# A change to a kernel

A Trainium2 kernel in Tile. Each change is traced through the code before it is run; then its result is given, and at the end why.

## The inputs

From the reference program:

~~~python
D_MODEL = 1024
BATCH = 1
SEQ = 1024
DEPTH = 2
GRID_W = 64
CTX_LEN = 256
HEAD_DIM = 64
ROPE_THETA = 10000.0
EPS = 1e-6
ATTN_SCALE = HEAD_DIM ** -0.5
Q_BLOCK = 128
ATT_WIDTH = D_MODEL // 2
ATT_HEADS = ATT_WIDTH // HEAD_DIM
ATT_KV_HEADS = ATT_HEADS // 4
ATT_GROUP = ATT_HEADS // ATT_KV_HEADS
ATT_KV_WIDTH = ATT_KV_HEADS * HEAD_DIM
POOL_WINDOWS = (2, 4, 8, 16)
POOL_WIDTH = D_MODEL // 4
POOL_GROUP_DIM = POOL_WIDTH // len(POOL_WINDOWS)
NA_WIDTH = D_MODEL // 4
NA_HEADS = NA_WIDTH // HEAD_DIM
NA_KH_MAX = 8
NA_KW = 16
MIX_WIDTH = ATT_WIDTH + POOL_WIDTH + NA_WIDTH
IN_SPLITS = (ATT_WIDTH, ATT_KV_WIDTH, ATT_KV_WIDTH, ATT_WIDTH,
             POOL_WIDTH, POOL_WIDTH,
             NA_WIDTH, NA_WIDTH, NA_WIDTH, NA_WIDTH)
IN_OFFSETS = tuple(int(o) for o in np.cumsum((0,) + IN_SPLITS))
IN_WIDTH = IN_OFFSETS[-1]
SPLIT_POINTS = IN_OFFSETS[1:-1]
kernel_name = "hybrid_parallel_heads_diffusion_block"
_drawn_inputs = setup_inputs
def setup_inputs(seed: int = 0) -> dict:
    key = jax.random.key(seed)
    ks = jax.random.split(key, 16)
    f32 = jnp.float32
    n = lambda k, shape: jax.random.normal(k, shape, f32)
    return {
        "x": n(ks[0], (BATCH, SEQ, D_MODEL)),
        "c": n(ks[1], (BATCH, D_MODEL)),
        "ctx": n(ks[2], (BATCH, CTX_LEN, D_MODEL)),
        "c_ctx": n(ks[3], (D_MODEL,)),
        "norm_gain": 1.0 + 0.02 * n(ks[4], (DEPTH, D_MODEL)),
        "w_mod": 0.5 * D_MODEL ** -0.5 * n(ks[5], (DEPTH, D_MODEL, 3 * D_MODEL)),
        "b_mod": 0.02 * n(ks[6], (DEPTH, 3 * D_MODEL)),
        "w_in": D_MODEL ** -0.5 * n(ks[7], (DEPTH, D_MODEL, IN_WIDTH)),
        "att_q_gain": 1.0 + 0.02 * n(ks[8], (DEPTH, HEAD_DIM)),
        "att_k_gain": 1.0 + 0.02 * n(ks[9], (DEPTH, HEAD_DIM)),
        "pool_w": POOL_GROUP_DIM ** -0.5 * n(ks[10], (DEPTH, len(POOL_WINDOWS), POOL_GROUP_DIM, POOL_GROUP_DIM)),
        "pool_scale": 1.0 + 0.02 * n(ks[11], (DEPTH, POOL_WIDTH)),
        "na_q_gain": 1.0 + 0.02 * n(ks[12], (DEPTH, HEAD_DIM)),
        "na_k_gain": 1.0 + 0.02 * n(ks[13], (DEPTH, HEAD_DIM)),
        "na_rpb": 0.1 * n(ks[14], (DEPTH, NA_HEADS, 2 * NA_KH_MAX - 1, 2 * NA_KW - 1)),
        "w_out": MIX_WIDTH ** -0.5 * n(ks[15], (DEPTH, MIX_WIDTH, D_MODEL)),
    }
def setup_inputs(seed=0):
    import zlib
    import numpy as np
    out = dict(_drawn_inputs(seed))
    spreads = {}
    factors = {'ctx': 5.203,
     'norm_gain': 8.0,
     'b_mod': 4.77,
     'att_q_gain': 8.0,
     'att_k_gain': 8.0,
     'pool_scale': 8.0,
     'na_q_gain': 8.0,
     'na_k_gain': 8.0,
     'na_rpb': 28.187}
    for name, (base, spread) in spreads.items():
        noise = np.random.default_rng([zlib.crc32(name.encode()), seed]).standard_normal(out[name].shape)
        drawn = base * np.exp(spread * noise) if base else spread * noise
        out[name] = __import__('jax').numpy.asarray(drawn.astype(out[name].dtype))
    for name, factor in factors.items():
        out[name] = (out[name] * factor).astype(out[name].dtype)
    return out
~~~

## The kernel

This version passes the check below. Parts that the changes do not touch are left out, as marked.

~~~python
from contextlib import ExitStack
import concourse.bass as bass
import concourse.tile as tile
from concourse import mybir
from concourse._compat import with_exitstack
F32 = mybir.dt.float32
F32R = mybir.dt.float32r
BF16 = mybir.dt.bfloat16
AF = mybir.ActivationFunctionType
ALU = mybir.AluOpType
AX = mybir.AxisListType
PSUM = bass.MemoryType.PSUM
DRAM = bass.MemoryType.DRAM
P = 128
D = 1024
SEQ = 1024
CTX = 256
NT = SEQ + CTX
DEPTH = 2
KT = D // P
NTL = SEQ // P
NTT = NT // P
HD = 64
EPS = 1e-6
FAR = 1e30
PB = 7
QB = 6
GA_AHEAD = 8
C_AQ, C_AK, C_AG, C_BZ, C_NQ, C_NV, C_NG = 0, 512, 768, 1280, 1792, 2304, 2560
POOL_W = (2, 4, 8, 16)
RPB_PAD = 64
RPB_H = 15 * 31
RPB_S = 2 * RPB_PAD + DEPTH * 4 * RPB_H
def na_keys(j):
    if j < 2:
        return 0, 4, 6 - 2 * j
    if j < 6:
        return j - 2, 5, None
    return 4, 4, 14 - 2 * j
# ... lines 40 to 42 left out
    def __init__(self):
        self.q = []
    def later(self, k, fn):
        self.q.append((k, fn))
    def tick(self):
        due = [fn for k, fn in self.q if k <= 0]
        self.q = [(k - 1, fn) for k, fn in self.q if k > 0]
        for fn in due:
            fn()
    def flush(self):
        while self.q:
            self.tick()
# ... lines 55 to 62 left out
):
    nc = tc.nc
    PE, ACT, DVE, POOL, SP = nc.tensor, nc.scalar, nc.vector, nc.gpsimd, nc.sync
    def pool(name, bufs=1, space=None, side=None):
        kw = {}
        if space is not None:
            kw["space"] = space
        if space is not DRAM:
            kw["reuse_waits"] = "tile"
        if side is not None:
            kw["side"] = side
        return tc.tile_pool(name=name, bufs=bufs, **kw)
# ... lines 75 to 80 left out
    ps_b = [pss.tile([P, 512], F32, name=f"ps_b{i}") for i in range(3)]
    ps_c = pss.tile([P, 512], F32, name="ps_c")
# ... lines 83 to 85 left out
    def use_banks(kind):
        wide.px.close()
        wp_ = wide.px.enter_context(pool(f"psw{wide.b}_{wide.n}", 1, PSUM))
        n, w = (4, 512) if kind == "one" else (2, 1024)
        wide.t = [wp_.tile([P, w], F32, name=f"ps_w{i}") for i in range(n)]
    def ps_wide(name):
        wide.n += 1
        return wide.t[wide.n % len(wide.t)]
    ps_pair = ps_bank = ps_wide
    def ps_one(name):
        wide.b += 1
        return ps_b[wide.b % 3]
    def ps_acc(name):
        return ps_c
    def dt_(shape, name, dt=F32):
        return dram.tile(shape, dt, name=name)
# ... lines 102 to 112 left out
    ident = const.tile([P, P], F32, name="ident")
    SP.dma_start(out=ident, in_=k_ident)
    ones = const.tile([P, 64], F32, name="ones")
    DVE.memset(ones, 1.0)
    onec = const.tile([P, 1], F32, name="onec")
    DVE.memset(onec, 1.0)
    cmask = const.tile([P, 64], F32, name="cmask")
    SP.dma_start(out=cmask, in_=k_mask)
    edge = const.tile([P, 2, 16], F32, name="edge")
    gcol = const.tile([P, 4, DEPTH], F32, name="gcol")
    def load_gains():
        for i, g in enumerate((na_k_gain, att_k_gain, att_q_gain, na_q_gain)):
            for hf in range(2):
                SP.dma_start(out=gcol[hf * 64:(hf + 1) * 64, i, :], in_=g.rearrange("l d -> d l"))
        for i, v in ((2, 0.125), (3, -0.125)):
            DVE.tensor_scalar(out=gcol[:, i], in0=gcol[:, i], scalar1=v, scalar2=None, op0=ALU.mult)
    hh = const.tile([P, KT, NT], F32R, name="hh")
    hl = const.tile([P, KT, NT], F32R, name="hl")
    cvec = const.tile([P, KT, 2], F32, name="cvec")
    acol = const.tile([P, DEPTH, 2, KT], F32, name="acol")
    bcol = const.tile([P, DEPTH, 2, KT], F32, name="bcol")
    nbcol = const.tile([P, DEPTH, 2, KT], F32, name="nbcol")
    def rsqrt(v, n, tag):
        t = small.tile([P, n], F32, tag=tag + "t", name="rs_t")
        y = small.tile([P, n], F32, tag=tag + "y", name="rs_y")
        a = small.tile([P, n], F32, tag=tag + "a", name="rs_a")
        ACT.activation(out=t, in_=v, func=AF.Ln)
        ACT.activation(out=y, in_=t, func=AF.Exp, scale=-0.5)
        DVE.tensor_tensor(out=a, in0=y, in1=y, op=ALU.mult)
        DVE.scalar_tensor_tensor(out=a, in0=a, scalar=-0.5, in1=v, op0=ALU.mult, op1=ALU.mult)
        DVE.scalar_tensor_tensor(out=y, in0=a, scalar=1.5, in1=y, op0=ALU.add, op1=ALU.mult)
        return y
    def sigmoid(dst, src):
        ACT.activation(out=dst, in_=src, func=AF.Exp, scale=-1.0)
        ACT.activation(out=dst, in_=dst, func=AF.Ln, bias=onec)
        ACT.activation(out=dst, in_=dst, func=AF.Exp, scale=-1.0)
    def mod_part(l, c0, wpool, wbufs):
        st = _Env()
        def step(k):
            if k == 0:
                st.b = wpool.tile([P, 256], F32, name="bmod")
# ... lines 154 to 158 left out
            for i in range(k, k + 2):
                ts.append(wpool.tile([P, D], F32, name="wmod", bufs=wbufs))
# ... lines 161 to 165 left out
            if k == KT - 2:
                m = wpool.tile([P, 256], F32, name="msb")
# ... lines 168 to 172 left out
    def mod_cols(l):
        g = small.tile([P, KT], F32, tag="gcol", name="gcol")
        SP.dma_start(out=g, in_=norm_gain[l].rearrange("(k p) -> p k", p=P))
        for v in range(2):
            SP.dma_start(out=bcol[:, l, v, :], in_=modd[l][v, 0:D].rearrange("(k p) -> p k", p=P))
            s = small.tile([P, KT], F32, tag="scol", name="scol")
            SP.dma_start(out=s, in_=modd[l][v, D:2 * D].rearrange("(k p) -> p k", p=P))
            DVE.scalar_tensor_tensor(out=acol[:, l, v, :], in0=s, scalar=1.0, in1=g, op0=ALU.add, op1=ALU.mult)
            DVE.tensor_scalar(out=nbcol[:, l, v, :], in0=bcol[:, l, v, :], scalar1=-1.0, scalar2=None, op0=ALU.mult)
    def rows3(t):
        return t.rearrange("p (k c) -> p k c", c=P)
    def h_norm(n, hp=None):
        ss = small.tile([P, 4], F32, tag="lnss", name="lnss")
        xts, outs = [], []
        def add(xt):
            o = rows3(hp.tile([P, D], F32, name="xn", bufs=4)) if hp else hl[:, :, NTL * P:(NTL + 1) * P]
            i = len(xts)
            xts.append(xt)
            outs.append(o if hp else xt)
            ACT.activation(out=o, in_=xt, func=AF.Square, accum_out=ss[:, i:i + 1])
        def done():
            vv = small.tile([P, 4], F32, tag="lnv", name="lnv")
            DVE.tensor_scalar(out=vv[:, :n], in0=ss[:, :n], scalar1=1.0 / D, scalar2=EPS, op0=ALU.mult, op1=ALU.add)
            y = rsqrt(vv[:, :n], n, "ln")
            for i, xt in enumerate(xts):
                DVE.tensor_scalar(out=outs[i], in0=xt, scalar1=y[:, i:i + 1], scalar2=None, op0=ALU.mult)
            return outs
        return add, done
    def h_norm_all(xts):
        add, done = h_norm(len(xts))
        for xt in xts:
            add(xt)
        return done()
    def h_steps(l, t0, xns, hp, tname="htmp"):
        n = len(xns)
        v = 0 if t0 < NTL else 1
        w = n * P
        def step(k):
            ps = ps_one("ps_ht")
            for i in range(n):
                PE.transpose(ps[:, i * P:(i + 1) * P], xns[i][:, k, :], ident)
            a, b, nb = acol[:, l, v, k:k + 1], bcol[:, l, v, k:k + 1], nbcol[:, l, v, k:k + 1]
            dst = hh[:, k, t0 * P:t0 * P + w]
            ACT.activation(out=dst, in_=ps[:, :w], func=AF.Identity, scale=a, bias=b)
            tmp = hp.tile([P, 512], F32, name=tname, bufs=2)
            POOL.tensor_scalar(out=tmp[:, :w], in0=dst.bitcast(F32), scalar1=1.0, scalar2=nb, op0=ALU.mult, op1=ALU.add)
            DVE.scalar_tensor_tensor(out=hl[:, k, t0 * P:t0 * P + w], in0=ps[:, :w], scalar=a, in1=tmp[:, :w],
                                     op0=ALU.mult, op1=ALU.subtract)
        return [lambda k=k: step(k) for k in range(KT)]
    def x_rows(t):
        return x[0, t * P:(t + 1) * P, :] if t < NTL else ctx_in[0, (t - NTL) * P:(t - NTL + 1) * P, :]
    def split_w(pair, raw, cols):
        ACT.activation(out=pair[0][:, cols], in_=raw, func=AF.Copy)
        DVE.tensor_tensor(out=pair[1][:, cols], in0=raw, in1=pair[0][:, cols].bitcast(F32), op=ALU.subtract)
    CHUNKS = ((0, 4), (4, 4), (8, 2))
    wst = ExitStack()
    wp = wst.enter_context(pool("wp0", side="right"))
    pmx = ExitStack()
    pm = pmx.enter_context(pool("pm", side="right"))
    stx = ExitStack()
    stg = stx.enter_context(pool("stg"))
    todo = []
    def load_x(t0, n, tiles):
        for i, xt in enumerate(tiles):
            SP.dma_start(out=xt, in_=rows3(x_rows(t0 + i)))
        return tiles
    x0 = load_x(0, 4, [rows3(pm.tile([P, D], F32, name="xt", bufs=8)) for _ in range(4)])
    vrow = pm.tile([40, P], F32, name="vrow")
    for r, v in ((0, c[0]), (8, c_ctx), (16, norm_gain[0]), (24, b_mod[0, 0:2 * D])):
        v = v.rearrange("(k p) -> k p", p=P)
        SP.dma_start(out=vrow[r:r + v.shape[0]], in_=v)
    sel = pm.tile([P, 2], F32, name="sel")
    SP.dma_start(out=sel, in_=k_sel)
    def mod_load(j):
        blk = stg.tile([P, KT, 256], F32, name="wmod", bufs=4)
        for i in range(2):
            SP.dma_start(out=blk[:, :, i * P:(i + 1) * P],
                         in_=w_mod[0, :, i * D + j * P:i * D + (j + 1) * P].rearrange("(k p) c -> p k c", p=P))
        return blk
    def mod_rows(blk):
        ps = ps_acc("ps_mod")
        for k in range(KT):
            g = k % 4 * 32
            PE.matmul(ps[g:g + 32, 0:256], csel[:, k, :], blk[:, k, :], start=(k < 4), stop=(k >= 4))
        m = pm.tile([P, 256], F32, name="mrows", bufs=2)
        ACT.activation(out=m, in_=ps[:, 0:256], func=AF.Copy)
        return m
    def mod_set(j, m):
        ps = ps_one("ps_sel")
        for i in range(2):
            PE.matmul(ps[:, 2 * i:2 * i + 2], m[:, i * P:(i + 1) * P], sel, start=True, stop=True)
        DVE.tensor_scalar(out=acol[:, 0, :, j], in0=ps[:, 2:4], scalar1=vcol[:, 32 + j:33 + j], scalar2=vcol[:, 16 + j:17 + j],
                          op0=ALU.add, op1=ALU.mult)
        DVE.tensor_scalar(out=bcol[:, 0, :, j], in0=ps[:, 0:2], scalar1=vcol[:, 24 + j:25 + j], scalar2=None, op0=ALU.add)
        DVE.tensor_scalar(out=nbcol[:, 0, :, j], in0=bcol[:, 0, :, j], scalar1=-1.0, scalar2=None, op0=ALU.mult)
    blocks = [mod_load(0)]
    ps = ps_one("ps_v")
    PE.transpose(ps[:, 0:40], vrow, ident[0:40, 0:40])
    vcol = pm.tile([P, 40], F32, name="vcol")
    DVE.tensor_copy(vcol, ps[:, 0:40])
    DVE.tensor_scalar(out=vcol[:, 32:40], in0=vcol[:, 32:40], scalar1=1.0, scalar2=None, op0=ALU.add)
    csig = pm.tile([P, 16], F32, name="csig")
    sigmoid(csig, vcol[:, 0:16])
    for v in range(2):
        DVE.tensor_tensor(out=cvec[:, :, v], in0=vcol[:, v * KT:(v + 1) * KT], in1=csig[:, v * KT:(v + 1) * KT], op=ALU.mult)
    csel = pm.tile([P, KT, 32], F32, name="csel")
    DVE.memset(csel, 0.0)
    DVE.tensor_copy(csel[:, :, 0:2], cvec)
    first_h = h_steps(0, 0, h_norm_all(x0), wp, "sig")
    def emit_bias(kz):
        z = kz.tile([64, RPB_PAD], F32, name="rpbz")
        DVE.memset(z, 0.0)
        SP.dma_start(out=rpbd[:, 0:RPB_PAD], in_=z)
        SP.dma_start(out=rpbd[:, RPB_S - RPB_PAD:], in_=z)
        SP.dma_start(out=rpbd[:, RPB_PAD:RPB_S - RPB_PAD],
                     in_=na_rpb.rearrange("l h a b -> (l h a b)").unsqueeze(0).to_broadcast([64, DEPTH * 4 * RPB_H]))
    def head(src, h, kind, cols):
        return src[h // 2, kind, h % 2 * 64:(h % 2 + 1) * 64, cols]
    def load_parts(t, src, h, cols, top=0):
        for kind in range(2):
            i = kind ^ top
            SP.dma_start(out=t[i * 64:(i + 1) * 64].bitcast(F32), in_=head(src, h, kind, cols))
    for l in range(DEPTH):
        last = l == DEPTH - 1
        ntq = NTL if last else NTT
        chunks = ((0, 512), (512, 512)) if last else ((0, 512), (512, 512), (1024, 256))
        lag = _Lag()
        env = _Env()
        left, right = ("right", "left") if l else ("left", "right")
        if l:
            wst = ExitStack()
            wp = wst.enter_context(pool(f"wp{l}", side=right))
        else:
            use_banks("one")
        def fill(n=1):
            for _ in range(n):
                if todo:
                    todo.pop(0)()
        def load_w_tile(cols, k):
            wh = wp.tile([P, 512], F32R, name="wh", bufs=9)
            wl = wp.tile([P, 512], F32R, name="wl", bufs=9)
            raw = wp.tile([P, 512], F32, name="wraw", bufs=4)
            o = 0
            for c0, w in cols:
                SP.dma_start(out=raw[:, o:o + w], in_=w_in[l, k * P:(k + 1) * P, c0:c0 + w])
                o += w
            split_w((wh, wl), raw[:, :o], slice(0, o))
            return wh, wl
        def load_w(cols):
            return [load_w_tile(cols, k) for k in range(KT)]
        def proj_tok(W, t, n, off=0):
            ps = ps_bank("ps_tok")
            ts_ = slice(t * P, (t + 1) * P)
            for k in range(KT):
                wh, wl = W[k]
                a, b = hh[:, k, ts_], hl[:, k, ts_]
                PE.matmul(ps[:, :n], a, wh[:, off:off + n], start=(k == 0), stop=False)
                PE.matmul(ps[:, :n], a, wl[:, off:off + n], start=False, stop=False)
                PE.matmul(ps[:, :n], b, wh[:, off:off + n], start=False, stop=(k == KT - 1))
            return ps
        def feat_step(ps, W, k, f, t0, n):
            wh, wl = W[k]
            fs, ts_ = slice(f * P, (f + 1) * P), slice(t0, t0 + n)
            PE.matmul(ps[:, :n], wh[:, fs], hh[:, k, ts_], start=(k == 0), stop=False)
            PE.matmul(ps[:, :n], wh[:, fs], hl[:, k, ts_], start=False, stop=False)
            PE.matmul(ps[:, :n], wl[:, fs], hh[:, k, ts_], start=False, stop=(k == KT - 1))
        def proj_feat(W, f, t0, n, bank=None):
            ps = (bank or ps_bank)("ps_feat")
            for k in range(KT):
                feat_step(ps, W, k, f, t0, n)
            return ps
        def silu_to(dst, ps, n, s=None):
            s = s or wp.tile([P, 512], F32, name="sig", bufs=2)
            sigmoid(s[:, :n], ps)
            DVE.tensor_tensor(out=dst, in0=ps, in1=s[:, :n], op=ALU.mult)
        ntok = SEQ if last else NT
        L = ntok + (24 if last else 32)
        streams = [(0, 8, SEQ)] + ([] if last else [(SEQ, 24 + SEQ, CTX)])
        def pool_mix(f):
            z = zt[:, f]
            sa = pb.tile([P, NT + 32], F32, name="sa", tag="sa")
            sb = pb.tile([P, NT + 32], F32, name="sb", tag="sb")
            pl = pb.tile([P, NT], F32, name="pl")
            cur, nxt, wid = z, sa, 1
            for g in range(2 * f + 2):
                n = L - 2 * wid + 1
                POOL.tensor_tensor(out=nxt[:, :n], in0=cur[:, :n], in1=cur[:, wid:wid + n], op=ALU.add)
                wid *= 2
                cur, nxt = nxt, (sb if nxt is sa else sa)
                if g >= 2 * f:
                    r = slice((g - 2 * f) * 64, (g - 2 * f + 1) * 64)
                    for d0, o, nn in streams:
                        lo = o - wid // 2
                        for e, i in ((0, lo), (8, lo + nn - 8)):
                            POOL.tensor_tensor(out=cur[r, i:i + 8], in0=cur[r, i:i + 8], in1=edge[r, f, e:e + 8], op=ALU.mult)
                        DVE.scalar_tensor_tensor(out=pl[r, d0:d0 + nn], in0=cur[r, lo:lo + nn], scalar=1.0 / wid,
                                                 in1=z[r, o:o + nn], op0=ALU.mult, op1=ALU.subtract)
            return pl
        def pool_out(f, pl):
            wbd = pb.tile([P, P], F32, name="wbd", bufs=2)
            DVE.memset(wbd, 0.0)
            for i in range(2):
                SP.dma_start(out=wbd[i * 64:(i + 1) * 64, i * 64:(i + 1) * 64], in_=pool_w[l, 2 * f + i])
            psc = pb.tile([P, 1], F32, name="psc", bufs=2)
            SP.dma_start(out=psc, in_=pool_scale[l, f * P:(f + 1) * P].unsqueeze(1))
            for t0, n in chunks:
                ps = ps_one("ps_pb")
                PE.matmul(ps[:, :n], wbd, pl[:, t0:t0 + n], start=True, stop=True)
                DVE.scalar_tensor_tensor(out=ub[:, f, t0:t0 + n], in0=ps[:, :n], scalar=psc, in1=ub[:, f, t0:t0 + n],
                                         op0=ALU.mult, op1=ALU.mult)
                SP.dma_start(out=upd[f, :, t0:t0 + n], in_=ub[:, f, t0:t0 + n])
        def pool_in(f, t0, n, ps):
            if f < 2:
                o = t0 + (8 if t0 < SEQ else 24)
                ACT.activation(out=zt[:, f, o:o + n], in_=ps[:, :n], func=AF.Copy)
            else:
                silu_to(ub[:, f - 2, t0:t0 + n], ps[:, :n], n)
        if l:
            W = early_w + [load_w_tile([(C_BZ, 512)], k) for k in range(2, KT)]
            banks = []
            for i in range(2):
                pr = ps_pair("ps_feat")
                banks += [pr[:, 0:512], pr[:, 512:1024]]
            for i in range(2):
                for k in range(2):
                    for f in (2 * i, 2 * i + 1):
                        feat_step(banks[f], W, k, f, 0, 512)
            for k in range(2, KT):
                for f in range(4):
                    feat_step(banks[f], W, k, f, 0, 512)
                if k > 3:
                    fill(2)
            oprx.close()
            prex.close()
            W[:2] = [load_w_tile([(C_BZ, 512)], k) for k in range(2)]
        else:
            W = []
            banks = [ps_bank("ps_feat") for _ in range(4)]
            rows = None
            x1 = [rows3(pm.tile([P, D], F32, name="xt", bufs=8)) for _ in range(4)]
            for j in range(KT + 4):
                if j < KT:
                    W.append(load_w_tile([(C_BZ, 512)], j))
                    if j + 1 < KT:
                        blocks.append(mod_load(j + 1))
                    if 2 <= j < 6:
                        load_x(2 + j, 1, x1[j - 2:j - 1])
                    nxt = mod_rows(blocks[j])
                if 1 <= j <= KT:
                    mod_set(j - 1, rows)
                    first_h[j - 1]()
                if j == 4:
                    add1, done1 = h_norm(4)
                if 4 <= j < 8:
                    add1(x1[j - 4])
                if j == 7:
                    todo += h_steps(0, 4, done1(), wp, "sig")
                if j == KT:
                    SP.dma_start(out=edge, in_=k_edge)
                    x2 = load_x(NTL, 2, [rows3(pm.tile([P, D], F32, name="xt", bufs=8)) for _ in range(2)])
                if j == KT + 2:
                    todo += h_steps(0, NTL, h_norm_all(x2), wp, "sig")
                rows = nxt
                if j > KT:
                    fill(2)
                if 3 <= j < KT + 3:
                    for f in range(4):
                        feat_step(banks[f], W, j - 3, f, 0, 512)
            stx.close()
        lay = ExitStack()
        lp = lay.enter_context(pool(f"lay{l}", side=left))
        if l:
            av = lp.tile([P, NTT, 128], F32, name="av")
        nv = lp.tile([P, NTT, 256], F32, name="nv")
        if not l:
            av = lp.tile([P, NTT, 128], F32, name="av")
        pbx = ExitStack()
        pb = pbx.enter_context(pool(f"pb{l}", side=left))
        env.pb = pb
        zt = pb.tile([P, 2, NT + 32], F32, name="zt")
        ub = pb.tile([P, 2, NT], F32, name="ub")
        DVE.memset(zt[:, :, 0:8], 0.0)
        DVE.memset(zt[:, :, 8 + SEQ:24 + SEQ], 0.0)
        if not last:
            DVE.memset(zt[:, :, 24 + NT:32 + NT], 0.0)
        for f in range(2):
            pool_in(f, 0, 512, banks[f])
        fill(2)
        for f in range(2, 4):
            pool_in(f, 0, 512, banks[f])
        for t0, n in chunks[1:2]:
            for f in range(4):
                pool_in(f, t0, n, proj_feat(W, f, t0, n, ps_one if l or f == 3 else None))
                fill(3)
        for t0, n in chunks[2:]:
            banks = [ps_bank("ps_feat") for _ in range(4)]
            for k in range(KT):
                for f in range(4):
                    feat_step(banks[f], W, k, f, t0, n)
            for f in range(4):
                pool_in(f, t0, n, banks[f])
        if l:
            use_banks("one")
        if l == 0:
            pmx.close()
            modp = pmx.enter_context(pool("modp", side="right"))
            todo += mod_part(0, 2 * D, modp, 3)
            for c0 in (0, D, 2 * D):
                todo += mod_part(1, c0, modp, 3)
            todo.append(lambda: mod_cols(1))
        pb = pbx.enter_context(pool(f"pc{l}", side=left))
        if l == 0:
            emit_bias(pb)
        pl = pool_mix(0)
        W = load_w([(C_NG, 256)])
        if l == 0:
            load_gains()
        for t in range(ntq):
            ps = proj_tok(W, t, 256)
            g = wp.tile([P, 512], F32, name="gate", bufs=2)
            silu_to(g[:, :256], ps[:, :256], 256)
            SP.dma_start(out=ngd[t], in_=g[:, :256])
            fill()
            if t == 3:
                pool_out(0, pl)
                pl = pool_mix(1)
        pool_out(1, pl)
        pbx.close()
        W = load_w([(C_AK, 256), (C_NV, 256)])
        ipx = ExitStack()
        def open_ip():
            env.ip = ipx.enter_context(pool(f"ip{l}", side=left))
            ip = env.ip
            cs, sn = [ip.tile([P, NTL, 64], F32, name=n) for n in ("cos", "sin")]
            SP.dma_start(out=cs, in_=k_cos)
            SP.dma_start(out=sn, in_=k_sin)
            env.tabs = {}
            for nm, gain in (("k", att_k_gain), ("q", att_q_gain)):
                g = ip.tile([P, 64], F32, name="g" + nm)
                SP.dma_start(out=g, in_=gain[l].unsqueeze(0).to_broadcast([P, 64]))
                if nm == "q":
                    POOL.tensor_scalar(out=g, in0=g, scalar1=0.125, scalar2=0.0, op0=ALU.mult, op1=ALU.add)
                ct = ip.tile([P, NTL, 64], F32, name="ct" + nm)
                st = ip.tile([P, NTL, 64], F32, name="st" + nm)
                POOL.tensor_tensor(out=ct, in0=cs, in1=g.unsqueeze(1).to_broadcast([P, NTL, 64]), op=ALU.mult)
                gv = g.rearrange("p (a h i) -> p a h i", a=2, h=2)
                nv_ = sn.rearrange("p t (a h i) -> p t a h i", a=2, h=2)
                sv = st.rearrange("p t (a h i) -> p t a h i", a=2, h=2)
                for a in range(2):
                    for hf in range(2):
                        POOL.tensor_tensor(out=sv[:, :, a, hf, :], in0=nv_[:, :, a, hf, :],
                                           in1=gv[:, a, 1 - hf, :].unsqueeze(1).to_broadcast([P, NTL, 16]), op=ALU.mult)
                env.tabs[nm] = (ct, st)
            env.gc = {nm: gcol[:, i, l:l + 1] for i, nm in enumerate(("nk", "ak", "aq", "nq"))}
        def qk_norm(ps, nh, t, rope):
            ip = env.ip
            w = nh * 64
            sq = ip.tile([P, 512], F32, name="sq", bufs=2)
            ACT.activation(out=sq[:, :w], in_=ps, func=AF.Square)
            ss = small.tile([P, 8], F32, tag="qss", name="qss")
            DVE.reduce_sum(out=ss[:, :nh], in_=sq[:, :w].rearrange("p (h d) -> p h d", d=64), axis=AX.X)
            v = small.tile([P, 8], F32, tag="qv", name="qv")
            DVE.tensor_scalar(out=v[:, :nh], in0=ss[:, :nh], scalar1=1.0 / HD, scalar2=EPS, op0=ALU.mult, op1=ALU.add)
            y = rsqrt(v[:, :nh], nh, "qk")
            xn = ip.tile([P, 512], F32, name="qkn", bufs=3)
            DVE.tensor_tensor(out=xn[:, :w].rearrange("p (h d) -> p h d", d=64),
                              in0=ps.rearrange("p (h d) -> p h d", d=64),
                              in1=y.unsqueeze(2).to_broadcast([P, nh, 64]), op=ALU.mult)
            if rope is None:
                return xn
            ct, st = env.tabs[rope]
            r = ip.tile([P, 512], F32, name="qkr", bufs=3)
            r2 = ip.tile([P, 512], F32, name="qkr2", bufs=1)
            POOL.tensor_tensor(out=r[:, :w].rearrange("p (h d) -> p h d", d=64),
                               in0=xn[:, :w].rearrange("p (h d) -> p h d", d=64),
                               in1=ct[:, t, :].unsqueeze(1).to_broadcast([P, nh, 64]), op=ALU.mult)
            xv = xn[:, :w].rearrange("p (h a f i) -> p h a f i", h=nh, a=2, f=2)
            rv = r2[:, :w].rearrange("p (h a f i) -> p h a f i", h=nh, a=2, f=2)
            sv = st[:, t, :].rearrange("p (a f i) -> p a f i", a=2, f=2)
            for a in range(2):
                for hf in range(2):
                    POOL.tensor_tensor(out=rv[:, :, a, hf, :], in0=xv[:, :, a, 1 - hf, :],
                                       in1=sv[:, a, hf, :].unsqueeze(1).to_broadcast([P, nh, 16]), op=ALU.mult)
            POOL.tensor_tensor(out=r[:, :w], in0=r[:, :w], in1=r2[:, :w], op=ALU.add)
            return r
        def qk_store(xr, np_, t, gain, dst):
            ps = ps_one("ps_qk").rearrange("p (a b) -> p a b", a=4)
            for i in range(np_):
                PE.transpose(ps[:, i, :], xr[:, i * P:(i + 1) * P], ident)
            hi = env.ip.tile([P, 4, P], F32R, name="qkhi", bufs=3)
            lo = env.ip.tile([P, 4, P], F32R, name="qklo", bufs=3)
            ts_ = slice(t * P, (t + 1) * P)
            if gain is None:
                ACT.activation(out=hi[:, :np_], in_=ps[:, :np_], func=AF.Copy)
                DVE.tensor_tensor(out=lo[:, :np_], in0=ps[:, :np_], in1=hi[:, :np_].bitcast(F32), op=ALU.subtract)
            else:
                ACT.activation(out=hi[:, :np_], in_=ps[:, :np_], func=AF.Identity, scale=gain)
                DVE.scalar_tensor_tensor(out=lo[:, :np_], in0=ps[:, :np_], scalar=gain, in1=hi[:, :np_].bitcast(F32),
                                         op0=ALU.mult, op1=ALU.subtract)
            for kind, part in enumerate((lo, hi)):
                SP.dma_start(out=dst[:, kind, :, ts_].rearrange("i p t -> p i t"), in_=part[:, :np_].bitcast(F32))
        open_ip()
        for t in list(range(NTL, NTT)) + list(range(NTL)):
            ps = proj_tok(W, t, 512)
            ACT.activation(out=av[:, t, :], in_=ps[:, 128:256], func=AF.Copy)
            ACT.activation(out=nv[:, t, :], in_=ps[:, 256:512], func=AF.Copy)
            lat = t < NTL
            xr = qk_norm(ps[:, 0:128], 2, t, "k" if lat else None)
            fill()
            lag.later(2, lambda xr=xr, t=t, lat=lat: qk_store(xr, 1, t, None if lat else env.gc["ak"], kad))
            lag.tick()
        W = load_w([(C_AQ, 512)])
        for t in range(ntq):
            ps = proj_tok(W, t, 512)
            lat = t < NTL
            xr = qk_norm(ps, 8, t, "q" if lat else None)
            fill()
            lag.later(2, lambda xr=xr, t=t, lat=lat: qk_store(xr, 4, t, None if lat else env.gc["aq"], qad))
            lag.tick()
        W = load_w([(C_NQ, 512)])
        for t in range(NTT):
            if t < ntq:
                ps = proj_tok(W, t, 512)
                xr = qk_norm(ps, 8, t, None)
                lag.later(2, lambda xr=xr, t=t: qk_store(xr, 2, t, env.gc["nq"], qnd))
                lag.later(2, lambda xr=xr, t=t: qk_store(xr[:, 256:512], 2, t, env.gc["nk"], knd))
                fill()
            else:
                ps = proj_tok(W, t, 256, 256)
                xr = qk_norm(ps[:, 0:256], 4, t, None)
                lag.later(2, lambda xr=xr, t=t: qk_store(xr, 2, t, env.gc["nk"], knd))
            lag.tick()
        W = load_w([(C_AG, 512)])
        gates = []
        def gate_tok(t):
            ps = proj_tok(W, t, 512)
            g = wp.tile([P, 512], F32, name="gate", bufs=2)
            silu_to(g, ps, 512)
            SP.dma_start(out=agc[t - NTL], in_=g)
        def gate_out(ps, f, t0, n, s=None):
            g = s or wp.tile([P, 512], F32, name="gate", bufs=2)
            silu_to(g, ps, 512, s)
            SP.dma_start(out=agd[f, :, t0:t0 + n], in_=g)
        def gate_feat(f, t0, n):
            gate_out(proj_feat(W, f, t0, n, ps_one if f == 3 else None), f, t0, n)
        gates = [lambda t=t: gate_tok(t) for t in range(NTL, ntq)]
        gates += [lambda f=f, t0=t0, n=n: gate_feat(f, t0, n) for f in range(4) for t0, n in chunks[:2]]
        for g in gates[:2]:
            g()
            lag.tick()
        lag.flush()
        fill(len(todo))
        pmx.close()
        ipx.close()
        akx, attx = ExitStack(), ExitStack()
        ak_ = akx.enter_context(pool(f"attk{l}", side=left))
        tab_bufs = [(ak_.tile([P, 14, 64], F32, name=f"ntab{i}"), ak_.tile([P, 10, 64], F32, name=f"itab{i}")) for i in range(2)]
        for T, I in tab_bufs:
            POOL.memset(I[0:64, 8:10], FAR)
            POOL.memset(I[64:128, 0:1], FAR)
            POOL.memset(I[64:128, 9:10], FAR)
        def kst():
            return ak_.tile([P, NT], F32R, name="kst", bufs=6)
        def load_twice(t, src, h, kind):
            for i in range(2):
                SP.dma_start(out=t[i * 64:(i + 1) * 64].bitcast(F32), in_=head(src, h, kind, slice(0, NT)))
            return t
        def load_gk(g):
            k1, k2 = load_twice(kst(), kad, g, 1), kst()
            SP.dma_start(out=k2[64:128].bitcast(F32), in_=head(kad, g, 0, slice(0, NT)))
            POOL.memset(k2[0:64].bitcast(F32), 0.0)
            POOL.memset(k2[0:1].bitcast(F32), 1.0)
            return k1, k2
        def na_table(h):
            T, I = tab_bufs[h % 2]
            for qr in range(2):
                off = RPB_PAD + (l * 4 + h) * RPB_H + (1 - qr) * 31 + 15
                SP.dma_start(out=T[qr * 64:(qr + 1) * 64],
                             in_=bass.AP(rpbd.tensor, rpbd.offset + off, [[RPB_S - 1, 64], [31, 14], [1, 64]]))
            DVE.tensor_tensor(out=T, in0=cmask.unsqueeze(1).to_broadcast([P, 14, 64]), in1=T, op=ALU.subtract)
        def na_inner(h):
            T, I = tab_bufs[h % 2]
            ACT.activation(out=I[0:64, 0:8], in_=T[0:64, 2:10], func=AF.Copy)
            ACT.activation(out=I[64:128, 1:9], in_=T[64:128, 3:11], func=AF.Copy)
        def load_nq(h, c0, n):
            t = ak_.tile([P, 512], F32R, name="nq", tag="q", bufs=QB)
            load_parts(t[:, :n], qnd, h, slice(c0, c0 + n))
            return t
        cur = {}
        def na_keys_load(pr):
            places = [(hh[:, 2 + hi, :], hl[:, 2 + hi, :]) if pr else (kst(), kst()) for hi in range(2)]
            cur["k", pr] = places
            return [lambda hi=hi, i=i, r=r: SP.dma_start(out=places[hi][i][r * 64:(r + 1) * 64].bitcast(F32),
                                                        in_=head(knd, 2 * pr + hi, 1 - i, slice(0, NT)))
                    for hi in range(2) for i in range(2) for r in range(2)]
        def na_q(pr, cc):
            cur["q", pr, cc] = [load_nq(2 * pr + hi, cc * 512, 512 if cc < 2 else 256) for hi in range(2)]
# ... lines 670 to 676 left out
        def store_u(f, t0, n, u, eng=DVE):
            dst = hh[:, f, t0:t0 + n]
            if eng is POOL:
                POOL.tensor_copy(out=dst, in_=u)
            else:
                ACT.activation(out=dst, in_=u, func=AF.Copy)
            eng.tensor_tensor(out=hl[:, f, t0:t0 + n], in0=u, in1=dst.bitcast(F32), op=ALU.subtract)
        def pool_u(f, t0, n):
            u = ap_.tile([P, 512], F32, name="fin", tag="fin", bufs=4)
            SP.dma_start(out=u[:, :n], in_=upd[f, :, t0:t0 + n])
            store_u(4 + f, t0, n, u[:, :n])
        def pair_unit(t, f, qs, ks, kbase, vs, k0, nk, tabs, gsrc, sign):
# ... lines 689 to 694 left out
            def load_gate():
                st.gate = ap_.tile([P, P], F32, name="ngate", bufs=3)
                SP.dma_start(out=st.gate, in_=gsrc)
            def scores(hi):
# ... lines 699 to 702 left out
                S = ps_pair("ps_s")
# ... lines 704 to 709 left out
                m = small.tile([P, 1], F32, tag="m2", name="m2")
                op = ALU.max if sign > 0 else ALU.min
                DVE.tensor_reduce(out=m, in_=S[:, 768:1024], axis=AX.X, op=op, negate=sign > 0)
                if nk:
                    m1 = small.tile([P, 1], F32, tag="m1", name="m1")
# ... lines 715 to 718 left out
            def weights(hi):
                if hi == 0:
                    if not env.att:
                        load_gate()
                    st.rg = ap_.tile([P, P], F32, name="rg", bufs=3)
                S, nm = st.s[hi]
                p = ap_.tile([P, 1024], F32, name="prob", tag="prob", bufs=PB)
                sm = small.tile([P, 1], F32, tag="sm", name="sm")
                ACT.activation(out=p[:, base:1024], in_=S[:, base:1024], func=AF.Exp, bias=nm, scale=float(sign), accum_out=sm)
                r = small.tile([P, 1], F32, tag="rr", name="rr")
# ... lines 729 to 732 left out
            def transposes(hi):
                p = st.p[hi]
                blocks = [p[:, base + i * P:base + (i + 1) * P] for i in range(nt)] + ([st.rg] if hi else [])
                pt = ap_.tile([P, 1024], F32, name="probt", tag="prob", bufs=PB)
                for i0 in range(0, len(blocks), 4):
                    part = blocks[i0:i0 + 4]
                    T = ps_one("ps_t")
# ... lines 740 to 747 left out
            def values():
                o_ps = ps_acc("ps_o")
                for i, kt in enumerate(tiles):
                    for hi in range(2):
                        PE.matmul(o_ps[hi * 64:(hi + 1) * 64, 0:P], vs(hi, kt), st.pt[hi][:, i * P:(i + 1) * P],
                                  start=(i == 0), stop=(i == nt - 1))
                u = ap_.tile([P, P], F32, name="una", bufs=2)
                DVE.tensor_tensor(out=u, in0=o_ps[:, 0:P], in1=st.pt[1][:, nt * P:(nt + 1) * P], op=ALU.mult)
                store_u(f, t * P, P, u, POOL)
            return scores, weights, transposes, values
        units, before = [], {}
        for h in range(2):
            before[3 + h] = [lambda h=h: na_inner(h)]
        def early(i, fn):
            before.setdefault(max(i, 0), []).append(fn)
# ... lines 763 to 787 left out
        def ctx_q(f):
            cur["cq", f] = []
            for hi in range(2):
                t2 = ap_.tile([P, 2, CTX], F32R, name="cq", tag="fin", bufs=4)
                load_parts(t2[:, 0], qad, 2 * f + hi, slice(SEQ, NT))
                POOL.memset(t2[0:64, 1].bitcast(F32), 0.0)
                SP.dma_start(out=t2[64:128, 1].bitcast(F32), in_=head(qad, 2 * f + hi, 1, slice(SEQ, NT)))
                cur["cq", f].append(t2)
# ... lines 796 to 816 left out
        def gk(g):
            if g not in gks:
                gks[g] = load_gk(g)
            return gks[g]
        def ga_unit(cc, g, pr):
# ... lines 822 to 826 left out
            def load():
                for hi in range(2):
                    load_parts(st.q1[hi], qad, 2 * f + hi, cs)
            def load2():
                for hi in range(2):
                    st.q2[hi] = ak_.tile([P, 512], F32R, name="gq", tag="q", bufs=QB)
                    load_parts(st.q2[hi], qad, 2 * f + hi, cs)
            def shift(i):
                hi, j = divmod(i, 10)
                if i == 0:
                    load2()
                    st.mx = small.tile([P, 2, 4, 3], F32, tag="gmx", name="gmx")
                q1, mx = st.q1[hi], st.mx[:, hi]
                k1 = gk(g)[0]
                S = ps_one("ps_m")
# ... lines 842 to 850 left out
                if hi and j == 9:
                    st.nn = small.tile([P, 8], F32, tag="gnn", name="gnn")
                    DVE.tensor_reduce(out=st.nn, in_=st.mx.rearrange("p h q k -> p (h q) k"), op=ALU.max, axis=AX.X, negate=True)
            def shift_rows():
                T = ps_one("ps_mt")
                PE.transpose(T[0:8, 0:P], st.nn, ident)
                r = ak_.tile([8, P], F32R, name="gmr", bufs=2)
                ACT.activation(out=r, in_=T[0:8, 0:P], func=AF.Copy)
                for hi in range(2):
                    SP.dma_start(out=st.q2[hi][0:1, :].rearrange("o (i p) -> o i p", p=P).bitcast(F32),
                                 in_=r[4 * hi:4 * hi + 4, :].bitcast(F32))
            def scores(hi, kp):
                k1, k2 = gk(g)
                S = ps_pair("ps_st").rearrange("p (a b) -> p a b", a=2)
# ... lines 865 to 868 left out
                p = ap_.tile([P, 2, 512], F32, name="gp", tag="prob", bufs=PB)
# ... lines 870 to 872 left out
                if kp == 1:
                    st.acc[hi] = ap_.tile([P, 1024], F32, name="gacc", tag="prob", bufs=PB)
# ... lines 875 to 880 left out
            def values(kp, i):
                if kp == 0 and i == 0:
                    st.o = ps_acc("ps_go")
                kt = 2 * kp + i
                for hi in range(2):
                    PE.matmul(st.o[hi * 64:(hi + 1) * 64, :], av[:, kt, g * 64:(g + 1) * 64], st.p[hi, kp][:, i, :],
                              start=(kt == 0), stop=(kt == NTT - 1))
                if kt == NTT - 1:
                    st.osb = ap_.tile([P, 512], F32, name="gosb", tag="fin", bufs=4)
                    ACT.activation(out=st.osb, in_=st.o, func=AF.Copy)
            def finish():
# ... lines 892 to 894 left out
                gt = ap_.tile([P, 512], F32, name="ggate", tag="fin", bufs=4)
                SP.dma_start(out=gt, in_=agd[f, :, cs])
                r0 = ap_.tile([P, 512], F32, name="gr0", tag="fin", bufs=4)
                ACT.activation(out=r0, in_=s_ps, func=AF.Ln)
                ACT.activation(out=r0, in_=r0, func=AF.Exp, scale=-1.0)
                t1 = ap_.tile([P, 512], F32, name="gt1", tag="fin", bufs=4)
# ... lines 901 to 929 left out
        def shift_step(n, least=0):
            for _ in range(n):
                if len(shifts) > least:
                    shifts.pop(0)()
        n_all = len(shifts)
        for n, u in enumerate(units + [None, None]):
# ... lines 936 to 948 left out
            if n == 1:
                gate_out(ps_gate, *last_gate, ap_.tile([P, 512], F32, name="fin", tag="fin", bufs=4))
# ... lines 951 to 955 left out
        wo = [(pre.tile([P, D], F32R, name="woh0"), pre.tile([P, D], F32R, name="wol0"))]
        for i in range(2):
            raw = pre.tile([P, 512], F32, name="woraw")
# ... lines 959 to 988 left out
        def wo_tiles(k):
            return op.tile([P, D], F32R, name=f"woh{k}"), op.tile([P, D], F32R, name=f"wol{k}")
        if l:
            wo += [wo_tiles(k) for k in range(1, KT)]
            raws = [op.tile([P, D], F32, name=f"woraw{i}") for i in range(3)][::-1]
        else:
            raws = [op.tile([P, D], F32, name=f"woraw{i}") for i in range(2)]
            w7 = wo_tiles(KT - 1)
            wo += [wo_tiles(k) for k in range(1, KT - 1)] + [w7]
            raws.append(op.tile([P, D], F32, name="woraw2"))
        def load_wo(k):
            raw = raws[(k - 1) % 3]
            SP.dma_start(out=raw, in_=w_out[l, k * P:(k + 1) * P, :])
            split_w(wo[k], raw, slice(0, D))
# ... lines 1003 to 1009 left out
        gb = opr.tile([P, D], F32, name="gateb")
        y = opr.tile([P, D], F32, name="yg")
# ... lines 1012 to 1014 left out
            def step(k):
                oh, ol = wo[k]
                a, b = hh[:, k, ts_], hl[:, k, ts_]
                for i2 in range(2):
                    cs = slice(i2 * 512, (i2 + 1) * 512)
                    PE.matmul(ps[:, i2, :], a, oh[:, cs], start=(k == 0), stop=False)
                    PE.matmul(ps[:, i2, :], a, ol[:, cs], start=False, stop=False)
                for i2 in range(2):
                    PE.matmul(ps[:, i2, :], b, oh[:, i2 * 512:(i2 + 1) * 512], start=False, stop=(k == KT - 1))
# ... lines 1024 to 1027 left out
        for t0, n in ochunks:
# ... lines 1029 to 1032 left out
            for i in range(n):
                t = t0 + i
                ts_ = slice(t * P, (t + 1) * P)
                xt = opr.tile([P, D], F32, name="xr", bufs=4)
# ... lines 1037 to 1057 left out
                else:
                    ps, f = proj_out(t)
                    for k in range(KT):
# ... lines 1061 to 1063 left out
                        if not last and t == NTL - 1 and k == 3:
                            early_w = []
                            for j in range(2):
                                w2 = pre.tile([P, D], F32R, name=("woh0", "wol0")[j])
                                w2 = w2[:, 0:512], w2[:, 512:1024]
                                raw = pre.tile([P, 512], F32, name="woraw")
# ... lines 1070 to 1085 left out
def _constants():
# ... lines 1087 to 1101 left out
    mask = np.tile(np.where(okc, 0.0, FAR).astype(np.float32), (2, 1))
# ... lines 1103 to 1111 left out
_INS = ['x', 'c', 'ctx', 'c_ctx', 'norm_gain', 'w_mod', 'b_mod', 'w_in', 'att_q_gain', 'att_k_gain',
        'pool_w', 'pool_scale', 'na_q_gain', 'na_k_gain', 'na_rpb', 'w_out']
_OUTS = [((1, 1024, 1024), 'float32')]
def kernel(**inputs):
# ... lines 1116 to 1122 left out
    for name in _INS:
        a = _np.ascontiguousarray(inputs[name])
        arrays[f"in_{name}_dram"] = a
        args.append(nc.dram_tensor(f"in_{name}_dram", a.shape, _mybir.dt.from_np(a.dtype), kind="ExternalInput").ap())
    for name, a in _constants().items():
        arrays[f"in_{name}_dram"] = a
        args.append(nc.dram_tensor(f"in_{name}_dram", a.shape, _mybir.dt.from_np(a.dtype), kind="ExternalInput").ap())
    for i, (shape, dtype) in enumerate(_OUTS):
        dt = _mybir.dt.from_np(_np.dtype(dtype))
        args.append(nc.dram_tensor(f"out_{i}_dram", shape, dt, kind="ExternalOutput").ap())
# ... lines 1133 to 1138 left out
~~~

## The check

Each version is built for the chip and then run in the instruction-level simulator with its race detector on. The run must end, and the outputs must be finite and agree with the reference within bounds. A version can fail by a data race, a semaphore race, a deadlock, NaN or inf, wrong values, a read of memory that it has not written, or a refusal by the build. The simulator fills memory that was never written with NaN and refuses most reads of bytes that still belong to an earlier tile. Tile gives a tile its slot at its first write; tiles of one tag take their slots in the order in which the code first writes them, while other ready work may be reordered; a deadlock over slots is found when the kernel is built. The race detector takes semaphore waits and drains, with what follows from them, as order. Queue order serves between TensorE's matmuls and transposes, except in the row-tile case below; on another engine it does not order a compute instruction's write after an earlier compute instruction's read, whatever the distance. It also counts as data races, when nothing orders them, two engines on one PSUM bank and 32-partition quadrant, reads included; two matmuls from different row tiles of one tiling mode into one bank and quadrant; and two Pool instructions in which different Q7 cores both read or both write the same 16 partitions, the cores being counted from each operand's start partition. A wait on an engine's compute instruction covers its earlier compute instructions. Most reads of SBUF or PSUM bytes last written under another tensor's name are refused, padding included.

## Change 1, to the kernel above

~~~diff
--- before.py
+++ after.py
@@ -410,7 +410,7 @@
             banks = [ps_bank("ps_feat") for _ in range(4)]
             rows = None
             x1 = [rows3(pm.tile([P, D], F32, name="xt", bufs=8)) for _ in range(4)]
-            for j in range(KT + 4):
+            for j in range(KT + 3):
                 if j < KT:
                     W.append(load_w_tile([(C_BZ, 512)], j))
                     if j + 1 < KT:
@@ -430,14 +430,14 @@
                 if j == KT:
                     SP.dma_start(out=edge, in_=k_edge)
                     x2 = load_x(NTL, 2, [rows3(pm.tile([P, D], F32, name="xt", bufs=8)) for _ in range(2)])
-                if j == KT + 2:
+                if j == KT + 1:
                     todo += h_steps(0, NTL, h_norm_all(x2), wp, "sig")
                 rows = nxt
                 if j > KT:
                     fill(2)
-                if 3 <= j < KT + 3:
+                if 2 <= j < KT + 2:
                     for f in range(4):
-                        feat_step(banks[f], W, j - 3, f, 0, 512)
+                        feat_step(banks[f], W, j - 2, f, 0, 512)
             stx.close()
         lay = ExitStack()
         lp = lay.enter_context(pool(f"lay{l}", side=left))
~~~

### Trace

1. The diff, hunk by hunk.
 - `range(KT + 4)` becomes `range(KT + 3)`: the layer-0 opening loop runs j = 0..10 instead of 0..11. This touches the number of `fill(2)` calls inside it.
 - `if j == KT + 2` becomes `if j == KT + 1`: `h_norm_all(x2)` and the queuing of the context `h_steps` move from j = 10 to j = 9. This touches the scratch in `hl[:, :, 1024:1152]` and the `lnss`/`lnv`/`ln` tags.
 - `feat_step(banks[f], W, j - 3, ...)` at 3 <= j < 11 becomes `j - 2` at 2 <= j < 10. This touches the four `ps_w` banks, `W[k]`, and `hh`/`hl[:, k, 0:512]`.

2. Is `hh[:, k, 0:512]` written before the earlier `feat_step` reads it? At iteration j, `first_h[j - 1]()` writes k = j-1 before the `feat_step` lines. At j = 2, k = 1 is written and k = 0, written at j = 1, is read. At j = 5, k = 4 is written and k = 3 is read. At j = 8, k = 7 is written and k = 6 is read. At j = 9, k = 7 is read. Each slice is written one iteration ahead by `ACT.activation(out=dst...)` and `DVE.scalar_tensor_tensor(out=hl...)`.

3. Are the `W` indices good? `W.append(load_w_tile(...))` runs for j = 0..7; the reads are W[0] at j = 2 up to W[7] at j = 9. All eight k still run for each bank, with `start=(k == 0)` at j = 2 and `stop` at j = 9. TensorE accumulates onto `has_written` bits that the first matmul resets, and each bank holds one group, so the accumulation is unchanged.

4. Can `x2` be normalised at j = 9? `x2 = load_x(...)` runs at j = 8, and the loads are tracked as writes of those tiles. The Square writes its elementwise output to `hl[:, :, NTL * P:(NTL + 1) * P]`; no real value of that range is produced before the context `h_steps` is popped, and those entries are queued behind eight others. `add1` used the same scratch at j = 4..7, which dependency tracking orders. This move is harmless.

5. How many `todo` entries are popped, and when? `todo` starts as `[]`. At j = 7, `todo += h_steps(0, 4, done1(), wp, "sig")` adds eight closures, k = 0..7, each writing `hh`/`hl[:, k, 512:1024]`. The pop is `if j > KT: fill(2)`.
 - Old loop: j = 9, 10, 11 pop six, k = 0..5. After the loop, the `fill(2)` between the two `pool_in` loops pops k = 6, 7. Eight in all, exactly the set needed.
 - New loop: j = 9 pops k = 0, 1 and j = 10 pops k = 2, 3. The loop ends. The `fill(2)` after `pool_in(f, 0, 512, banks[f])` for f = 0, 1 pops k = 4, 5. Six in all.
 The context entries added at j = 9 go to the tail of the list, so they do not change which closures are popped.

6. Does anything pop k = 6, 7 before the second chunk reads them? The next lines are `for f in range(2, 4): pool_in(...)`, which pops nothing, then `for t0, n in chunks[1:2]` with (512, 512). For f = 0, `proj_feat(W, f, t0, n, ...)` is evaluated as an argument, before `fill(3)`. It loops k = 0..7 and calls `feat_step(ps, W, k, 0, 512, 512)`, whose moving operands are `hh[:, k, 512:1024]` and `hl[:, k, 512:1024]`. For k = 6 and 7 no instruction writing those columns has yet been emitted. `fill(3)` after f = 0 then emits k = 6, 7 and context k = 0, too late for f = 0.

7. Could another line have written `hh[:, 6:8, 512:1024]`? `first_h` covers columns 0:512; the scratch squares touch only `hl` columns 1024:1152; `store_u` and the attention key loads come later. `hh` and `hl` come from `const`, with no memset printed. Could the scheduler put the late write in front? Dependencies follow program order: the later write becomes a write after read and must follow the f = 0 matmuls. So the read of unwritten bytes holds on every schedule.

8. Remaining places: for f = 1..3 all eight k exist. The context chunk comes after 6 + 4*3 = 18 possible pops against 16 queued closures, so its `hh` columns are complete. `stx.close()` follows the last `mod_rows` at j = 7, which is unaffected. No new slot wait arises, since `ps_w`, `ps_b` and `ps_c` are fixed tiles.

9. Weighing: the earlier `feat_step` and `x2` moves are sound, but dropping one iteration loses one `fill(2)`. The first matmuls of the second token chunk at k = 6 therefore read `hh[:, 6, 512:1024]`, which nothing has written. That is certain and comes early, before any NaN could reach an output. The forecast is a read of memory that was never written; NaN on the way is the other name for the same fault.

Verdict before the run: it reads memory that it has not written, or goes out of bounds (chance of passing: 3 in 100).

### Result

The version read memory that it had not written, or went out of bounds.

~~~text
RuntimeError: Attempt to read data for sbuf tensor hh_95 (id: 12) accessed memory that's uninitialized
~~~

## Trying a fix

Steps 5 to 7 found this fault: hh_95 in the message is hh, whose columns 512 to 1023 at k = 6 and 7 were read unwritten. The repair must supply two more pops before the second chunk; the layer-0 loop lost them, so fill(3) there leaves layer 1 alone.

~~~diff
--- before.py
+++ after.py
@@ -435,5 +435,5 @@
                 rows = nxt
                 if j > KT:
-                    fill(2)
+                    fill(3)
                 if 2 <= j < KT + 2:
                     for f in range(4):
~~~

Iterations j = 9 and 10 now pop six closures and the fill(2) after two pool_in calls pops k = 6 and 7, eight as before. Four pops of three then empty the eight context entries before the third chunk. The new order of ps_b and sig uses, and the x2 normalisation one iteration earlier, could hide a second fault; those tiles are tracked and no pool grows, so passing is likely. Chance of passing: 91 in 100.

The patched version passed the check.

The run confirms that two more pops in the layer-0 loop close the fault (not run on a chip). The patch cures it: the late writes are issued before the f = 0 projection, and no line of the change is undone. It gives up only the old spacing, three closures per trip instead of two. The `fill(2)` between the two `pool_in` loops could by count become `fill(4)`, which was not run, but layer 1 shares that line.

## Why change 1 failed

The check's text gives the rule: a version can fail by a read of memory that it has not written, as the f = 0 matmuls' read of `hh` does here. Emission order decides it, since a write that the code issues after a read can only follow that read. Before the change, the trip at j = 11 popped k = 4 and 5, so that the `fill(2)` between the `pool_in` loops reached k = 6 and 7 in front of the f = 0 projection.

A chip would be harmed too: those matmuls would multiply whatever bytes lay there, and the later writes could not correct the f = 0 sums.

The trace in hindsight. The forecast was right. Steps 5 and 6 decided it, and their counts hold on recounting. Step 8 supports "No new slot wait arises" with the fixed PSUM tiles alone and does not examine the two slots that `h_steps` takes under the name "sig". The patched version passes with the earlier `feat_step` and the earlier `x2` normalisation both kept, so the simulator accepts the two moves together; neither was run alone.

To carry over. When a change alters how often or where a deferred-work list is drained, as when the draining loop loses a trip, recount the entries popped before the first direct reader of what those entries write, including whether each drain stands before or after that read.
